# A change to a kernel

A Trainium2 kernel in raw Bass. Each change is traced through the code before it is run; then its result is given, and at the end why.

## The inputs

From the reference program:

~~~python
D_MODEL = 1024
BATCH = 1
SEQ = 1024
DEPTH = 2
N_MIXERS = 3
POOL_WINDOWS = (2, 4, 8, 16)
POOL_GROUPS = len(POOL_WINDOWS)
POOL_GROUP_DIM = D_MODEL // POOL_GROUPS
SGU_CHUNK = 128
SGU_WIDTH = D_MODEL
SGU_HEAD_DIM = 128
SGU_HEADS = SGU_WIDTH // SGU_HEAD_DIM
MLA_HEADS = 16
MLA_Q_LORA = 256
MLA_KV_LORA = 128
MLA_NOPE = 128
MLA_ROPE = 64
MLA_V = 128
ROPE_THETA = 10000.0
Q_BLOCK = 128
D_FF = 4 * D_MODEL
RMS_EPS = 1e-6
LN_EPS = 1e-5
MAX_POS_OFFSET = 4096
N_POOL_LAYERS = len(range(0, DEPTH, N_MIXERS))
N_SGU_LAYERS = len(range(1, DEPTH, N_MIXERS))
N_MLA_LAYERS = len(range(2, DEPTH, N_MIXERS))
DEPTH_2 = 1
GRID_W = 64
HEAD_DIM = 64
D_MIX = D_MODEL
A_HEADS = 8
A_KV_HEADS = 2
B_HEADS = 8
A_WIDTH = A_HEADS * HEAD_DIM
A_KV_WIDTH = A_KV_HEADS * HEAD_DIM
B_WIDTH = B_HEADS * HEAD_DIM
SPLITS = (A_WIDTH, A_KV_WIDTH, A_KV_WIDTH, A_WIDTH, B_WIDTH, B_WIDTH, B_WIDTH, B_WIDTH)
D_IN = sum(SPLITS)
AXIS_DIM = HEAD_DIM // 2
ROPE_PAIRS = AXIS_DIM // 2
def setup_inputs(seed=0):
    out = dict(first_inputs(seed))
    for name, value in second_inputs(seed + 1).items():
        if name != "x":
            out[name + "_2"] = value
    return out
def setup_inputs(seed=0):
    import zlib
    import numpy as np
    out = dict(_drawn_inputs(seed))
    spreads = {}
    factors = {'sgu_ln_g': 4.222,
     'sgu_ln_b': 8.0,
     'sgu_b_s': 2.808,
     'norm_gain_2': 8.0,
     'q_norm_a_2': 8.0,
     'k_norm_a_2': 8.0,
     'na_rpb_2': 35.89,
     'final_norm_gain_2': 7.776}
    for name, (base, spread) in spreads.items():
        noise = np.random.default_rng([zlib.crc32(name.encode()), seed]).standard_normal(out[name].shape)
        drawn = base * np.exp(spread * noise) if base else spread * noise
        out[name] = __import__('jax').numpy.asarray(drawn.astype(out[name].dtype))
    for name, factor in factors.items():
        out[name] = (out[name] * factor).astype(out[name].dtype)
    return out
~~~

## The kernel

This version passes the check below. Parts that the changes do not touch are left out, as marked.

~~~python
import concourse.bass as bass
import numpy as np
from concourse import mybir
F32 = mybir.dt.float32
F32R = mybir.dt.float32r
ALU = mybir.AluOpType
ACT = mybir.ActivationFunctionType
AX_X = mybir.AxisListType.X
P = 128
S = 1024
D = 1024
KT = D // P
NH = 2
H = S // NH
# ... lines 15 to 21 left out
A_BANKS, D_BANKS = 2, 4
# ... lines 23 to 43 left out
    first = [min(max(r - NKH // 2, 0), ROWS - NKH) for r in (2 * qt, 2 * qt + 1)]
# ... lines 45 to 63 left out
    def add(self, **more):
        for name, k in more.items():
            self.n[name] += k
# ... lines 67 to 71 left out
    def loads(self, n, first=0, ahead=0):
# ... lines 73 to 89 left out
def build(nc, x_in, cols_in, const_in, ada_w, pool_w, sgu_in, sgu_ws, sgu_bs, sgu_out, w1, w2,
# ... lines 91 to 110 left out
    both = sb("both", [P, 4])
# ... lines 112 to 125 left out
    TA = sb("TA", [P, 2, H])
    TB = sb("TB", [P, 2, H])
    SQ = sb("SQ", [P, 2, H])
    NB = sb("NB", [P, 4, H], at=t_at)
    SUM = sb("SUM", [P, H])
    acc_at = top[0] = t_at + 16 * S
    acc = sb("acc", [P, D])
    SUM2 = sb("SUM2", [P, H], at=m_at)
    Vhi = sb("Vhi", [P, 2, KT, P], F32R, at=t_at)
    Vlo = sb("Vlo", [P, 2, KT, P], F32R, at=t_at + 4 * 2 * S)
    ws = sb("ws", [P, KT, P], at=acc_at)
    bs = sb("bs", [P, KT, P])
    WShi = sb("WShi", [P, 2, P], F32R)
    WSlo = sb("WSlo", [P, 2, P], F32R)
    V = sb("V", [P, KT, D], at=m_at)
    bstat = sb("bstat", [P, KT, 2, 6], at=t_at)
    mv = sb("mv", [P, KT, 2])
    vstd = sb("vstd", [P, KT])
    vrs = sb("vrs", [P, KT])
    PW = sb("PW", [P, UNIT], at=m_at + 32 * S)
    PO = sb("PO", [P, KT, S], at=h_at + 4 * KT * S)
    XSQ = sb("XSQ", [P, 4, S], at=t_at)
    PAD = 16
    PH = sb("PH", [P, 2, PAD + S], at=m_at + 4 * H)
    PS = sb("PS", [P, 2, PAD + S], at=m_at + 4 * H + 8 * (PAD + S))
    PG = sb("PG", [P, KT, S], at=h_at)
    PF = sb("PF", [P, 16], at=m_at + 4 * H + 24 * (PAD + S) )
    acc2 = sb("acc2", [P, D], at=m_at + 28 * S)
    w_at = m_at + 32 * S
    rows = sb("rows", [1, 2, D], at=w_at + 4 * UNIT)
    row2 = sb("row2", [1, 1, D], at=w_at + 12 * UNIT + 4 * D)
    window = sb("window", [P, 4])
    shift = sb("shift", [P, KT])
    QX = nc.dram_tensor("q_heads", (2, 16, HD, S), F32).ap()
    KX = nc.dram_tensor("k_heads", (2, 12, HD, S), F32).ap()
    VX = nc.dram_tensor("v_heads", (12, S, 2, HD), F32).ap()
    NF, NI = 14 * GRID, 9 * GRID
    BX = nc.dram_tensor("position_bias", (8, P, NF + NI), F32).ap()
    OH = sb("OH", [P, SLOTS, H], F32R, at=m_at)
    OL = sb("OL", [P, SLOTS, H], F32R, at=m_at + 4 * SLOTS * H)
    copies = [sb(f"TA{i}", [P, H], at=x_at + at * S) for i, at in enumerate((20, 22, 24, 30, 12))]
    squared = [sb(f"TB{i}", [P, H], at=t_at + at * S) for i, at in enumerate((4, 6, 10, 12))]
    rope = sb("rope", [P, 2, S], at=acc_at)
    QN = sb("QN", [P, 2, H], at=x_at + 8 * S)
    RT = sb("RT", [P, 2, H], at=x_at + 12 * S)
    COS = sb("COS", [P, 2, H], at=t_at)
    RF = sb("RF", [P, 2, H], at=x_at + 16 * S)
    HR = sb("HR", [P, 2, 8])
    HX = sb("HX", [P, 4, P], at=t_at + 8 * S)
    VF = sb("VF", [P, NH, H], at=x_at + 26 * S)
    qg8 = sb("qg8", [P, 2])
    QS = sb("QS", [P, 2, S], F32R, at=m_at)
    KH = sb("KH", [P, 2, S], F32R, at=m_at + 8 * S)
    KL = sb("KL", [P, 2, S], F32R, at=m_at + 16 * S)
    VT = sb("VT", [P, 2, QT, P], F32R, at=m_at + 24 * S)
    spare = 1 - LAST_SLOT
    bias = (sb("bias0", [P, NF + NI], at=w_at + 4 * UNIT * spare), sb("bias1", [P, NF + NI], at=w_at + 4 * UNIT * (2 + spare)))
    mask = sb("mask", [P, NF + NI], at=acc_at + 9 * S // 2)
    W4hi = sb("W4hi", [P, 2, UNIT], F32R, at=m_at)
    W4lo = sb("W4lo", [P, 2, UNIT], F32R, at=m_at + 8 * UNIT)
    SC = sb("biased", [P, 2, NI], at=t_at + 8 * S)
    PE_ = sb("probs", [P, 2, S], at=t_at)
    neg_max = sb("neg_max", [P, 4])
    top_score = sb("top_score", [P, 2])
    den = sb("den", [P, 4])
    rden = sb("rden", [P, 4])
    PTh = sb("PTh", [P, 2, QT, H], F32R, at=h_at)
    PTl = sb("PTl", [P, 2, QT, H], F32R, at=h_at + 4 * KT * S)
    OT = sb("OT", [P, 2, H], at=acc_at - 7 * S // 2)
    OS = sb("OS", [P, 2, H], at=acc_at + S // 2)
    x_saved = nc.dram_tensor("x_saved", (D, S), F32).ap()
    PS_ALL = nc.alloc_psum_tensor("banks", [P, 8, H], F32)
    A, Dn, B6, B7 = PS_ALL[:, 0:2, :], PS_ALL[:, 2:6, :], PS_ALL[:, 6, :], PS_ALL[:, 7, :]
    SB_, TP, OB = PS_ALL[:, 0:4, :], PS_ALL[:, 4:6, :], PS_ALL[:, 6:8, :]
    def col(name):
        a, b = COLS[name]
        return cols[:, a:b]
    def con(name):
        a, b = CONST[name]
        return const[:, a:b]
    def half(hf):
        return slice(hf * H, (hf + 1) * H)
    def value_bank(c, t):
        return PS_ALL[:, ((0, 1, 3, 4, 5, 6, 7, 2), (0, 1, 3, 4, 5, 2, 0, 1))[c][t], :]
    def up_bank(i, first):
        return PS_ALL[:, (0, 1, 3, 4)[i] if first else i % A_BANKS, :]
    def stats(hf):
        return (B6, A[:, 1, :])[hf]
    def pair_of(hf, v):
        return stats(hf)[:, 0:8].rearrange("p (t v) -> p v t", v=2)[:, v, :]
    def tile(order, i):
        return (i // KT, i % KT) if order == "down" else (i % 4 // 2, 2 * (i // 4) + i % 2)
    def sums(order, hf):
        return SUM if order == "down" or hf == 0 else SUM2
    def adds(order, i):
        return sum(1 <= tile(order, n)[1] < summed(order) for n in range(i + 1))
    def summed(order):
        return KT - 2 if order == "pooled" else KT - 1
    def pooled_bank(n):
        return PS_ALL[:, (2, 3, 4, 5, 7, 6, 1, 2, 3, 4, 5, 7, 2, 3, 4, 5)[n], :]
    def complete(order, hf):
        return KT * (hf + 1) if order == "down" else 14 + 2 * hf
    def pooled_tile(n):
        return KT - 2 - n // 2 * 2 + n % 2
    def mod_columns(cc):
        return Dn[:, 0, cc * KT:cc * KT + KT] if cc < 2 else A[:, 0, cc * KT:cc * KT + KT]
    def row_bank(cc, h):
        return PS_ALL[0:1, (2, 4, 0)[cc] + h, :]
    def last_weights(c):
        if c < 2:
            slot = LAST_SLOT if c == 0 else 1 - LAST_SLOT
            return Whi[:, slot, :], Wlo[:, slot, :]
        return W4hi[:, c - 2, :], W4lo[:, c - 2, :]
    def head_bank(r):
        return PS_ALL[:, (0, 3, 4, 5)[r] if r < 4 else r % A_BANKS, :]
    def chain_steps(r, middle=False):
        if middle:
            return {5: (2,), 6: (4,)}.get(r, ())
        return {0: (), 1: (), 2: (), 3: (0,), 4: (1,), 5: (3,), 6: (5,)}.get(r, (r - 1,))
    def half_of(r):
        return r % 4 // 2 if r < 8 else r - 8
    sem = nc.alloc_semaphore
    cols_loaded, const_loaded = sem("cols_loaded"), sem("const_loaded")
    x_loaded = [sem(f"x_loaded{k}") for k in range(KT)]
    stage_in = [sem(f"stage_filled{i}") for i in range(STAGES)]
    unit_done = sem("unit_done")
    w_hi = sem("weight_hi")
    a_ready, a_free = sem("a_ready"), sem("a_free")
    d_ready, d_free = sem("d_ready"), sem("d_free")
    tb_ready = sem("tb_ready")
    ta_ready = sem("ta_ready")
    hi_done, lo_done = sem("hi_done"), sem("lo_done")
    sq_done, sum_done, stat_done = sem("square_done"), sem("sum_done"), sem("stat_done")
    g_sq_ready = sem("g_sq_ready")
    std_ready, both_ready, std1_ready = sem("std_ready"), sem("both_ready"), sem("std1_ready")
    x_rescaled = sem("x_rescaled")
    r1_own, r1_ready = sem("r1_own"), sem("r1_ready")
    rstd_own, rstd_ready = sem("rstd_own"), sem("rstd_ready")
    x_sum, x_std, x_rstd = sem("x_sum"), sem("x_std"), sem("x_rstd")
    row_ready, row_copied = sem("row_ready"), sem("row_copied")
    x_paired, x_spread = sem("x_paired"), sem("x_spread")
    own_window, shift_ready = sem("own_window"), sem("shift_ready")
    pooled_g = sem("pooled_scaled")
    pool_w_loaded = sem("pool_w_loaded")
    ada_half, ada_sum, mod_done = sem("ada_half"), sem("ada_sum"), sem("mod_done")
    dve_own, c_ready, set_ready = sem("dve_own"), sem("c_ready"), sem("set_ready")
    gain_ready = sem("gain_ready")
    ws_loaded, ws_masked, bs_ready = sem("ws_loaded"), sem("ws_masked"), sem("bs_ready")
    x_stored, x_back, x_back_first = sem("x_stored"), sem("x_back"), sem("x_back_first")
    x_home = [sem(f"x_home{hf}") for hf in range(NH)]
    bs_own, row_sum = sem("bs_own"), sem("row_sum")
    v_std, v_norm = sem("v_std"), sem("v_norm")
    mixed_own = sem("mixed_own")
    x_scaled = sem("x_scaled")
    slot_stored = [sem(f"slot_stored{i}") for i in range(SLOTS)]
    out_hi, out_lo = sem("slot_hi"), sem("slot_lo")
    rope_loaded, bias_built = sem("rope_loaded"), sem("bias_built")
    head_copied, ss_ready, sd_done = sem("head_copied"), sem("head_sums"), sem("head_std")
    hx_own, hx_done, hs_ready, cos_done = sem("hx_own"), sem("hx_done"), sem("hs_ready"), sem("cos_done")
    qn_done, rot_ready, rf_done = sem("head_normed"), sem("head_rotated"), sem("roped")
    qk_loaded = [sem(f"qk_loaded{i}") for i in range(2)]
    v_loaded = [sem(f"v_loaded{i}") for i in range(2)]
    bias_loaded = [sem(f"bias_loaded{i}") for i in range(2)]
    bias_masked, mask_loaded, bias_added = sem("bias_masked"), sem("mask_loaded"), sem("bias_added")
    s_ready, max_done, exp_done = sem("s_ready"), sem("max_done"), sem("exp_done")
    rd_done, probs_scaled = sem("rd_done"), sem("probs_scaled")
    sums_seen = sem("sums_seen")
    pad_zeroed, window_zeroed = sem("pad_zeroed"), sem("window_zeroed")
    t_ready, th_done, tl_done = sem("t_ready"), sem("th_done"), sem("tl_done")
# ... lines 295 to 322 left out
    def walk(eng, parts):
        do = {**dict.fromkeys(STEPS, nothing), **parts}
        T = Tally()
# ... lines 326 to 351 left out
        def norm(which, order="down"):
            do["norm"](T, which, order)
            count_norm(which == 4, order)
# ... lines 355 to 362 left out
        T.add(q=KT)
        do["pool"](T)
        T.add(u=21, ada=8, mod=4, w=2, c=1, b=16, g=1, d=16)
# ... lines 366 to 407 left out
        T.add(sp=1)
# ... lines 409 to 411 left out
        T.add(a=1)
        split(src_values(1, 0))
        do["values"](T, 0, range(1, 8))
        T.add(a=7)
        split(src_values(1, 1))
        do["values"](T, 1, range(5))
        T.add(a=5)
        split(src_in(sgu_in, 0))
        do["values"](T, 1, range(5, 8))
        T.add(a=3, c=4)
# ... lines 422 to 432 left out
        T.add(h=2 * KT)
# ... lines 434 to 441 left out
        T.add(sp=1)
        norm(4)
        ahead = [src_in(w_in2, c) for c in range(1, 13)] + [src_in(w_out2, c) for c in range(4)]
        for T.lead in range(2):
            do["ahead"](T, ahead[T.lead])
        T.lead = 2
# ... lines 448 to 452 left out
        T.add(c=-1)
        do["v_a"](T)
        T.add(a=2, c=1)
        step("silu", nxt(3), dict(a=4), 0)
        stores("vals", 0, P, P)
        T.add(d=8, o=8, ol=8)
# ... lines 459 to 486 left out
        T.add(x=2 * KT, d=16, h=2 * KT)
# ... lines 488 to 490 left out
    def load_head(eng, T, kind, i, e, what, ahead=0):
# ... lines 492 to 517 left out
    with block:
# ... lines 519 to 790 left out
        def _(act):
# ... lines 792 to 825 left out
            def norm_hi(T, which, n):
                hf, k = n // KT, n % KT
                shift = 0.0 if which == 4 else mod[:, which // 2, (which % 2) * 3 * KT + k:(which % 2) * 3 * KT + k + 1]
# ... lines 829 to 883 left out
            def norm(T, which, order):
                if order != "down":
                    deviation(T, order, 0)
                else:
                    norm_hi(T, which, 2)
                deviation(T, order, 1, which == 4)
                for n in range(3 if order == "down" else 0, 2 * KT):
                    norm_hi(T, which, n)
# ... lines 892 to 997 left out
            def head_std(r):
                if r >= 0:
                    act.wait_ge(ss_ready, r + 1)
                    reach(act, hx_own, r - 1)
                    nc.scalar.activation(HR[:, r % 2, :], Dn[:, 0, 0:8], ACT.Sqrt, scale=1.0 / HD,
# ... lines 1003 to 1007 left out
            def plain(T, what, head):
                for i in range(4):
                    slot = slot_for(T, i)
                    act.wait_ge(d_ready, T("d", i + 1))
                    nc.scalar.activation(OH[:, slot, :], Dn[:, i, :], ACT.Copy,
# ... lines 1013 to 1020 left out
            def vals(T, head, at, n, tokens=range(QT)):
                for i in tokens:
                    slot = slot_for(T, i)
                    act.wait_ge(d_ready, T("d", i + 1))
                    nc.scalar.activation(OH[:, slot, 0:n], Dn[:, i % 4, 0:n], ACT.Copy).then_inc(out_hi, 1)
# ... lines 1026 to 1081 left out
        def _(dve):
# ... lines 1083 to 1122 left out
            def make_gain(T, which):
                if which == 4:
# ... lines 1125 to 1130 left out
                l, sc = which // 2, (which % 2) * 3 * KT + KT
                dve.wait_ge(mod_done, T("mod"))
                nc.vector.scalar_tensor_tensor(out=gain[:, which, :], in0=mod[:, l, sc:sc + KT], scalar=1.0,
                                               in1=col(("mix_g", "mlp_g")[which % 2] + str(l)), op0=ALU.add,
# ... lines 1135 to 1237 left out
            def norm_scaled(T, which, n):
# ... lines 1239 to 1243 left out
                nc.vector.scalar_tensor_tensor(out=NB[:, n % 4, :], in0=X[:, k, half(hf)],
                                               scalar=gain[:, which, k:k + 1], in1=(B7, Dn[:, 0, :])[hf],
                                               op0=ALU.mult, op1=ALU.mult).then_inc(tb_ready, 1)
            def norm_lo(T, which, n):
                hf, k = n // KT, n % KT
                shift = 0.0 if which == 4 else mod[:, which // 2, (which % 2) * 3 * KT + k:(which % 2) * 3 * KT + k + 1]
# ... lines 1250 to 1262 left out
            def norm(T, which, order):
                begun = 3 if order == "down" else 0
                if not begun:
                    make_gain(T, which)
                    invert(T, 0)
                for n in range(begun, 2 * KT + 2):
                    if n == begun + 2:
                        invert(T, 1, which == 4)
                    if n < 2 * KT:
                        norm_scaled(T, which, n)
                    if n >= 2:
                        norm_lo(T, which, n - 2)
# ... lines 1275 to 1278 left out
            def add_to_x(T, gate, then, split_at=()):
                for hf in range(NH):
                    for k in range(KT):
# ... lines 1282 to 1287 left out
                        nc.vector.scalar_tensor_tensor(out=X[:, k, half(hf)], in0=Dn[:, i % D_BANKS, :],
# ... lines 1289 to 1326 left out
            def mix(T, j):
                for h in range(2):
                    head = 2 * j + h
                    for hf in range(NH):
# ... lines 1331 to 1334 left out
                        bank = Dn[:, i % D_BANKS, :]
# ... lines 1336 to 1369 left out
            def last(T):
                for i in range(2 * KT):
# ... lines 1372 to 1381 left out
                    nc.vector.tensor_tensor(X[:, k, half(hf)], Dn[:, i % D_BANKS, :], X[:, k, half(hf)],
# ... lines 1383 to 1391 left out
            def scaled(T, n):
# ... lines 1393 to 1395 left out
                nc.vector.scalar_tensor_tensor(out=X[:, k, half(hf)], in0=X[:, k, half(hf)],
                                               scalar=col("final2")[:, k:k + 1], in1=(B7, Dn[:, 0, :])[hf],
                                               op0=ALU.mult, op1=ALU.mult).then_inc(x_scaled, 1)
            def project(T, j, gate, first, then=None):
# ... lines 1400 to 1403 left out
                for i in range(4):
                    hf, k = i // 2, FT * j + i % 2
                    dve.wait_ge(d_ready, T("d", i + 1))
                    nc.vector.scalar_tensor_tensor(out=X[:, k, half(hf)], in0=Dn[:, i, :], scalar=gate[:, k:k + 1],
# ... lines 1408 to 1457 left out
            def plain(T, what, head):
                for i in range(4):
                    slot = (T.n["o"] + i) % SLOTS
                    dve.wait_ge(out_hi, T("o", i + 1))
                    nc.vector.scalar_tensor_tensor(out=OL[:, slot, :], in0=Dn[:, i, :],
# ... lines 1463 to 1469 left out
            def vals(T, head, at, n):
                for i in range(QT):
                    slot = (T.n["o"] + i) % SLOTS
                    dve.wait_ge(out_hi, T("o", i + 1))
                    nc.vector.tensor_tensor(OL[:, slot, 0:n], Dn[:, i % 4, 0:n], OH[:, slot, 0:n].bitcast(F32),
# ... lines 1475 to 1547 left out
        def _(pe):
# ... lines 1549 to 1581 left out
                stat(T, hf, SQ[:, i % 2, :], False, True)
            def both_stats(T, i):
                hf, k = tile("down", i)
                pe.wait_ge(sq_done, T("q", i + 1))
                pe.wait_ge(g_sq_ready, 2)
                stat(T, hf, SQ[:, i % 2, :], k == 0, k == KT - 1, g_sq[:, k, :])
            def spread(T, hf, bank):
                pe.wait_ge(rstd_own, T("n", hf + 1))
                if T.n["n"] == 0:
                    pe.wait_ge(const_loaded, 16)
                along_columns(bank).then_inc(rstd_ready, 1)
            def along_columns(bank, values=rstd):
                for t in range(4):
                    ins = nc.tensor.matmul(bank[:, t * P:(t + 1) * P], values[:, t:t + 1].broadcast_to([P, P]),
                                           con("ident"), start=True, stop=True)
                return ins
            def completed(T, i, then):
                if i == 2:
                    reach(pe, mod_done, T("mod"))
                    reach(pe, std_ready, T("n"))
                if then == 4 and i >= 2:
                    both_stats(T, i - 2)
                elif i == 9:
                    first_seven(T, "down", 0)
                elif i == 10:
                    eighth(T, "down", 0)
                if i == 12:
                    reach(pe, tb_ready, T("b"))
                    spread(T, 0, B7)
            def ada_rows(u):
                cc, q = u // 4, u % 4
                if u == 0:
                    pe.wait_ge(c_ready, 1)
                if u == 8:
                    pe.wait_ge(x_std, 2)
                pe.wait_ge(stage_in[u % STAGES], 16 * (u // STAGES + 1))
                for k in range(2):
                    for h in range(2):
                        ins = nc.tensor.matmul(row_bank(cc, h), c_act[:, 2 * q + k:2 * q + k + 1],
                                               stage[:, u % STAGES, k * D + h * H:k * D + (h + 1) * H],
                                               start=q + k == 0, stop=q + k == 4)
                        if q == 3 and k == 1 and h == 0:
                            ins.then_inc(row_ready, 1)
                ins.then_inc(unit_done, 1)
            def turn_rows(cc):
                pe.wait_ge(row_copied, 2 * cc + 2)
                row = rows[0:1, cc] if cc < 2 else row2[0:1, 0]
                for j in range(KT):
                    ins = nc.tensor.matmul(mod_columns(cc)[:, j:j + 1], row[:, j * P:(j + 1) * P], ones[0:1, 0:1],
                                           start=True, stop=True)
                return ins
            def opening(T):
                for m in range(4):
                    pe.wait_ge(x_paired, m + 1)
                    for hf in range(NH):
                        for t in range(4):
                            at = hf * H + t * P
                            ins = nc.tensor.matmul(stats(hf)[:, t:t + 1], XSQ[:, 2 * m % 4, at:at + P], ones[:, 0:1],
                                                   start=m == t == 0, stop=m == t == 3)
                        ins.then_inc(x_sum, 1)
                pe.wait_ge(const_loaded, 16)
                for hf, bank in enumerate((B7, B6)):
                    pe.wait_ge(x_rstd, hf + 1)
                    for t in range(4):
                        ins = nc.tensor.matmul(bank[:, t * P:(t + 1) * P], std1[:, hf, t:t + 1].broadcast_to([P, P]),
                                               con("ident"), start=True, stop=True)
                    ins.then_inc(x_spread, 1)
                for u in range(9):
                    ada_rows(u)
                turn_rows(0)
                turn_rows(1).then_inc(ada_sum, 1)
            def norm(T, which, order):
                if which == 4:
                    both_stats(T, 14)
                    both_stats(T, 15)
                elif order == "pooled":
                    pooled_stats(T, 1)
                else:
                    first_seven(T, order, 1)
                    eighth(T, order, 1)
# ... lines 1662 to 1669 stand in the diff
                    hf, d, n = i // 2, i % 2, 4 * j + i
                    reach(pe, d_free, n - 6 if n < 12 else n - 4)
                    if n == 4:
                        pe.wait_ge(tb_ready, 2 * KT)
                    for kk in range(2):
                        pe.wait_ge(pooled_g, 2 * j + kk + 1)
                        w = (2 * g + kk) * 2 * P + d * P
                        ins = nc.tensor.matmul(pooled_bank(n), PW[:, w:w + P], PG[:, 2 * g + kk, half(hf)],
                                               start=kk == 0, stop=kk == 1)
                    ins.then_inc(d_ready, 1)
            def pooled_stats(T, hf):
                pe.wait_ge(sum_done, T("s", adds("pooled", 9 + 2 * hf)))
                stat(T, hf, sums("pooled", hf), True, False)
                for i in (12 + 2 * hf, 13 + 2 * hf):
                    pe.wait_ge(sq_done, T("q", i + 1))
                    stat(T, hf, SQ[:, i % 2, :], False, i % 2 == 1)
            def pool(T):
                for u in (9, 10, 11):
                    ada_rows(u)
                pe.wait_ge(pool_w_loaded, 16)
                pe.wait_ge(mod_done, 1)
                pool_group(T, 0)
                turn_rows(2).then_inc(ada_sum, 1)
                pool_group(T, 1)
                T.add(u=16, mod=2)
                mods(T, 0, 3)
                T.add(u=-16, mod=-2)
                pool_group(T, 2)
                pool_group(T, 3)
                T.add(u=20, mod=3)
                mods(T, 0, 4, acc2)
                T.add(u=-20, mod=-3)
                pooled_stats(T, 0)
            def up(T, par, first=False):
                pe.wait_ge(unit_done, T("uc"))
                for hf in range(NH):
                    if first:
                        for k in range(KT):
# ... lines 1708 to 1713 stand in the diff
                        for k in range(KT):
                            tile_of_up(T, hf, f, k, False)
            def tile_of_up(T, hf, f, k, first):
                ins = product(up_bank(hf * FT + f, first), weights(T, k * UC + f * P),
                              (Hhi[:, k, half(hf)], Hlo[:, k, half(hf)]), k == 0, k == KT - 1)
                if k == KT - 1:
                    ins.then_inc(a_ready, 1)
            def down(T, gate, par, ahead, then=None):
                pe.wait_ge(unit_done, T("uc"))
                for hf in range(NH):
                    for k in range(KT):
                        i = hf * KT + k
                        reach(pe, d_free, T("d", i - D_BANKS + 1))
                        for f in range(FT):
                            if i == 0:
                                pe.wait_ge(lo_done, T("h", -ahead))
                            ins = product(Dn[:, i % D_BANKS, :], weights(T, f * D + k * P),
                                          (Mhi[:, par, f, half(hf)], Mlo[:, par, f, half(hf)]), f == 0, f == FT - 1)
                        ins.then_inc(d_ready, 1)
                        if then is not None:
                            completed(T, i, then)
            def spatial(T):
                pe.wait_ge(ws_masked, KT)
                pe.wait_ge(a_free, T("a", -8))
                for g, bank in enumerate((B6, B7)):
                    ins = nc.tensor.matmul(bank, ones[:], ws[:, 4 * g:4 * g + 4, :], start=True, stop=True)
                ins.then_inc(row_sum, 1)
            def values(T, c, tokens):
                if tokens[0] > 0:
                    return
                a0 = T.n["c"] % 2
                if c == 0:
                    pe.wait_ge(unit_done, T("u", -1))
                    value_part(T, 0, 0, range(4), a0, True)
                    value_part(T, 0, 0, range(4, 8), a0)
                    pe.wait_ge(unit_done, T("u"))
                    value_part(T, 0, 1, range(8), 1 - a0)
                    return
                for part in range(2):
                    tokens = range(4 * part, 4 * part + 4)
                    pe.wait_ge(unit_done, T("u", -1))
                    value_part(T, 1, 0, tokens, a0)
                    pe.wait_ge(unit_done, T("u"))
                    value_part(T, 1, 1, tokens, 1 - a0)
# ... lines 1758 to 1763 stand in the diff
                        if c == 0 and t == 7:
                            pe.wait_ge(tb_ready, T("b"))
                        if c == 1:
                            pe.wait_ge(a_free, T("a", (t if t < 5 else t + 2) - 7))
                    if c == 0:
                        pe.wait_ge(lo_done, T("h", KT * (t // 4) + k + 1 - 2 * KT))
                    bank, tok, w = value_bank(c, t), slice(t * P, (t + 1) * P), slice(k % 4 * H, (k % 4 + 1) * H)
                    nc.tensor.matmul(bank, Hhi[:, k, tok], Whi[:, slot, w], start=k == 0, stop=False)
                    nc.tensor.matmul(bank, Hhi[:, k, tok], Wlo[:, slot, w], start=False, stop=False)
                    ins = nc.tensor.matmul(bank, Hlo[:, k, tok], Whi[:, slot, w], start=False, stop=k == KT - 1)
                    if k == KT - 1:
                        ins.then_inc(a_ready, 1)
            def mix(T, j):
                for h in range(2):
                    pe.wait_ge(lo_done, T("h", 2 * h - 2))
                    for hf in range(NH):
                        i = 2 * h + hf
                        reach(pe, d_free, T("d", i - D_BANKS + 1))
                        for n in range(4):
                            ins = product(Dn[:, i, n * P:(n + 1) * P], (Vhi[:, h, 4 * hf + n, :], Vlo[:, h, 4 * hf + n, :]),
                                          (WShi[:, h, :], WSlo[:, h, :]), True, True)
                        ins.then_inc(d_ready, 1)
            def project(T, j, gate, first, then=None):
                pe.wait_ge(unit_done, T("uc"))
                for i in range(4):
                    hf, f = i // 2, i % 2
                    reach(pe, d_free, T("d", i - D_BANKS + 1))
                    for k in range(KT):
                        if first and f == 0:
                            pe.wait_ge(lo_done, T("h", hf * KT + k + 1 - 2 * KT))
                        ins = product(Dn[:, i, :], weights(T, k * UC + f * P),
                                      (Hhi[:, k, half(hf)], Hlo[:, k, half(hf)]), k == 0, k == KT - 1)
                    ins.then_inc(d_ready, 1)
                    if then is not None and 4 * j + i == 14:
                        reach(pe, std_ready, T("n"))
                        pe.wait_ge(bs_ready, KT)
                        first_seven(T, "project", 0)
                    if then is not None and 4 * j + i == 15:
                        eighth(T, "project", 0)
            def last_part(T, i, first, after):
                hf, k = i // KT, i % KT
                hi, lo = last_weights(k // FT)
                for n in range(first, after):
                    kk = LAST_SPLIT[n]
                    at = kk * UC + k % FT * P
                    if k == 0:
                        pe.wait_ge(lo_done, T("h", hf * KT + n + 1))
                    ins = product(Dn[:, i % D_BANKS, :], (hi[:, at:at + P], lo[:, at:at + P]),
                                  (Hhi[:, kk, half(hf)], Hlo[:, kk, half(hf)]), n == 0, n == KT - 1)
                return ins
            def last(T):
                for i in range(2 * KT):
                    if i % 2 == 0 and i < KT:
                        pe.wait_ge(unit_done, T("u", i // 2 - 3))
                    reach(pe, d_free, T("d", i - D_BANKS + 1))
                    last_part(T, i, 2 if i == 0 else 0, KT).then_inc(d_ready, 1)
                    if i == 0:
                        pe.wait_ge(r1_own, 1)
                        for hf in range(NH):
                            along_columns(A[:, hf, :], std1[:, hf, :]).then_inc(r1_ready, 1)
                    if i == 2:
                        reach(pe, std_ready, T("n"))
                    if i == 9:
                        pe.wait_ge(os_done, T("vg"))
                        first_seven(T, "down", 0)
                    if i == 10:
                        eighth(T, "down", 0)
                    if i == 12:
                        spread(T, 0, B7)
                pe.wait_ge(x_rescaled, 2 * KT)
                first_seven(T, "down", 1)
                eighth(T, "down", 1)
                spread(T, 1, Dn[:, 0, :])
            def heads(T, what, j, nf):
                pe.wait_ge(unit_done, T("uc"))
                if T.n["r"] == 0:
                    return first_heads(T)
                for i in range(2 * nf):
                    hf, f, r = i // nf, i % nf, T.n["r"] + i
                    reach(pe, a_free, T("a", {4: -3, 5: -4}.get(r, i - 1)))
                    for k in range(KT):
                        head_tile(T, r, hf, f, k)
                        if k == 3:
                            head_steps(T, chain_steps(r, middle=True))
                    head_steps(T, chain_steps(r))
            def first_heads(T):
                pe.wait_ge(d_free, T("d"))
                for hf in range(NH):
                    for k in range(KT):
                        pe.wait_ge(lo_done, T("h", hf * KT + k + 1 - 2 * KT))
# ... lines 1854 to 1862 stand in the diff
                              (Hhi[:, k, half(hf)], Hlo[:, k, half(hf)]), k == 0, k == KT - 1)
                if k == KT - 1:
                    ins.then_inc(a_ready, 1)
            def head_steps(T, steps):
                for n in steps:
                    head_sum(T, n)
                    head_spread(n - 1)
                    rotate(n - 2)
            def head_sum(T, r):
                if r >= 0:
                    pe.wait_ge(a_free, r + 1 + T.n["a"] - T.n["r"])
                    if r == 0:
                        pe.wait_ge(tb_ready, T("b"))
                    reach(pe, sd_done, r)
                    for t in range(4):
                        ins = nc.tensor.matmul(Dn[:, 0, 2 * t:2 * t + 2], squared[r % len(squared)][:, t * P:(t + 1) * P],
                                               con("pairs")[:, 0:P:HD], start=True, stop=True)
                    ins.then_inc(ss_ready, 1)
            def head_spread(r):
                if r >= 0:
                    pe.wait_ge(hx_done, r + 1)
                    reach(pe, qn_done, r)
                    for t in range(4):
                        ins = nc.tensor.matmul(B6[:, t * P:(t + 1) * P], HX[:, t, :], con("ident"),
                                               start=True, stop=True)
                    ins.then_inc(hs_ready, 1)
            def rotate(r):
                if r >= 0:
                    pe.wait_ge(qn_done, r + 1)
                    reach(pe, rf_done, r)
                    nc.tensor.matmul(B7, con("rot"), QN[:, r % 2, :], start=True, stop=True).then_inc(rot_ready, 1)
            def plain(T, what, head):
                project(T, 0, None, False)
            def v_a(T):
                for hf in range(NH):
                    reach(pe, a_free, T("a", hf - A_BANKS + 1))
                    for k in range(KT):
                        ins = product(A[:, hf, :], weights(T, k * UC + P),
                                      (Hhi[:, k, half(hf)], Hlo[:, k, half(hf)]), k == 0, k == KT - 1)
                    ins.then_inc(a_ready, 1)
                    if hf == 0:
                        head_sum(T, 9)
                    head_spread(8 + hf)
                    rotate(7 + hf)
            def silu(T, j):
                if j > 0:
                    return up(T, 0)
                pe.wait_ge(unit_done, T("uc"))
                for i in range(4):
                    hf, f = i // FT, i % FT
                    reach(pe, a_free, T("a", i - A_BANKS + 1))
                    for k in range(KT):
                        tile_of_up(T, hf, f, k, False)
                    if i == 0:
                        rotate(9)
                        pe.wait_ge(sd_done, 10)
                    if i < 2:
                        turn_values(T, i)
            def turn_values(T, hf):
                pe.wait_ge(a_free, T("a", hf - 1))
                for t in range(4):
                    reach(pe, d_free, T("d", 4 * hf + t - D_BANKS + 1))
                    nc.tensor.transpose(Dn[:, t, 0:P], VF[:, hf, t * P:(t + 1) * P], con("ident")).then_inc(d_ready, 1)
            def vals(T, head, at, n):
                pe.wait_ge(unit_done, T("uc"))
                c = T.n["c"] % 2
                for i in range(QT):
                    reach(pe, d_free, T("d", i - D_BANKS + 1))
                    tok, bank = slice(i * P, (i + 1) * P), Dn[:, i % D_BANKS, 0:n]
                    for k in range(KT):
                        w = slice(k * UC + at, k * UC + at + n)
                        nc.tensor.matmul(bank, Hhi[:, k, tok], Whi[:, c, w], start=k == 0, stop=False)
                        nc.tensor.matmul(bank, Hhi[:, k, tok], Wlo[:, c, w], start=False, stop=False)
                        ins = nc.tensor.matmul(bank, Hlo[:, k, tok], Whi[:, c, w], start=False, stop=k == KT - 1)
                    ins.then_inc(d_ready, 1)
            def scores(T, u, kind, n, before):
                e, qt = u // QT, u % QT
                k0 = 0 if kind == "A" else neighbourhood(qt)[0] * GRID
                if qt == 0:
                    pe.wait_ge(qk_loaded[e], T.loads(6 * 16))
# ... lines 1943 to 2032 left out
    both = np.concatenate([full.reshape(P, -1), inner.reshape(P, -1)], axis=1)
# ... lines 2034 to 2067 left out
~~~

## The check

Each version is built for the chip and then run in the instruction-level simulator with its race detector on. The run must end, and the outputs must be finite and agree with the reference within bounds. A version can fail by a data race, a semaphore race, a deadlock, NaN or inf, wrong values, a read of memory that it has not written, or a refusal by the build. The simulator fills memory that was never written with NaN and refuses most reads of bytes that still belong to an earlier tile.

## Change 1, to the kernel above

~~~diff
--- before.py
+++ after.py
@@ -1662,8 +1662,10 @@
                 if order != "down":
                     pe.wait_ge(tb_ready, T("b"))
                     spread(T, 0, B7)
-                if which != 4:
-                    spread(T, 1, Dn[:, 0, :])
+            def second_spread(T):
+                T.add(n=-2)
+                spread(T, 1, Dn[:, 0, :])
+                T.add(n=2)
             def pool_group(T, j):
                 g = 3 - j
                 for i in range(4):
@@ -1708,6 +1710,8 @@
                             pe.wait_ge(lo_done, T("h", hf * KT + k + 1 - 2 * KT))
                             for f in range(FT):
                                 tile_of_up(T, hf, f, k, True)
+                            if hf == 0 and k == 2:
+                                second_spread(T)
                         continue
                     for f in range(FT):
                         reach(pe, a_free, T("a", hf * FT + f - A_BANKS + 1))
@@ -1758,6 +1762,8 @@
             def value_part(T, c, kh, tokens, slot, k_first=False):
                 ks = range(4 * kh, 4 * kh + 4)
                 for t, k in [(t, k) for k in ks for t in tokens] if k_first else [(t, k) for t in tokens for k in ks]:
+                    if k_first and (t, k) == (0, 3):
+                        second_spread(T)
                     if k == 0:
                         if c == 0 and t == 6:
                             pe.wait_ge(tb_ready, T("b", -KT))
@@ -1854,9 +1860,7 @@
                         for f in range(FT):
                             head_tile(T, hf * FT + f, hf, f, k)
                         if hf == 0 and k == 2:
-                            T.add(n=-2)
-                            spread(T, 1, Dn[:, 0, :])
-                            T.add(n=2)
+                            second_spread(T)
                 head_steps(T, chain_steps(3))
             def head_tile(T, r, hf, f, k):
                 ins = product(head_bank(r), weights(T, k * UC + f * P),
~~~

### Trace

1. The hunks in order.
 - `norm` on PE: `if which != 4: spread(T, 1, Dn[:, 0, :])` goes. A helper `second_spread` takes its place: `T.add(n=-2)`, the same spread, `T.add(n=2)`. It touches `rstd_own`, `rstd_ready`, `rstd` and bank 2 (`Dn[:, 0, :]`).
 - `up(first=True)`: `second_spread(T)` after `hf == 0 and k == 2`. Its neighbours write `up_bank` 0, 1 (hf 0) and 3, 4 (hf 1).
 - `value_part`: `second_spread(T)` in front of `(t, k) == (0, 3)` when `k_first`. Its neighbours write `value_bank(0, t)`: 0, 1, 3, 4 for t = 0..3.
 - `first_heads`: the three inline lines become the helper.

2. Is every second spread still issued once per norm? Norm 4 had its spread in `first_heads` and keeps it. `value_part(T, 0, 0, range(4), a0, True)` is the only `k_first` call, and `ks` is `range(0, 4)` there, so (0, 3) occurs once, after 12 (t, k) pairs. `up` with `first` issues it once. The call sites that pass `first` to `up` are left out; they presumably follow the norms 1 and 3. The three-line form is the one `first_heads` already used after `count_norm`, so `spread` waits for the same `rstd_own` count, provided that `count_norm`, left out, adds 2 for the other norms too. The old call ran before `count_norm` with no correction, which agrees with that.

3. Can the later spread deadlock? DVE's `norm` reaches `norm_scaled(8)`, the first user of the second spread, at loop n = 8. Before that it has run `norm_lo(5)` at n = 7. PE in front of the spread needs `lo_done` for k = 0, 1, 2 only: `norm_lo(2)` runs at n = 4. `invert(T, 1)` runs at n = 2 (begun 0) or n = 5 (begun 3), needing PE's half-1 statistics, which PE's `norm` issues before any of this. No cycle: PE waits on tiles 0..2 and `rstd_own`, and DVE waits on the spread at tile 8 only.

4. Is bank 2 free at the new moment? In `up` the open accumulations are in banks 0 and 1; in the values, 0, 1, 3, 4; in the heads, 0 and 3. Bank 2 takes t = 7 later, behind `pe.wait_ge(tb_ready, T("b"))`, when all scaled tiles are done. The spread's `start=True` clears bits of its own bank only, as the Trainium skill's PSUM page states, so open groups elsewhere survive. This closes.

5. What did the removed block order? The old spread made PE wait for `rstd_own`, hence for the half-1 inversion, hence for the read of the half-1 statistics, before any following product. Those statistics are in `stats(1)`, which is `A[:, 1, :]`, bank 1. PE's `norm` ends by writing them: `first_seven(T, order, 1)` and `eighth(T, order, 1)`, or `pooled_stats(T, 1)`. The next writer of bank 1 must now be ordered behind their reader by something else. The question for each site: which wait does it?

6. `up` after a norm with order "pooled" or "project". There `begun = 0`. DVE's loop: n = 0 and 1 scale; n = 2 runs `invert(T, 1, ...)`, then `norm_scaled(2)`, then `norm_lo(0)`. Bank 1 is first written for k = 0, f = 1, after `lo_done` for tile 0. That increment follows `invert(T, 1)` on DVE's FIFO queue, and the inversion needs the deviation taken from bank 1. Likewise ACT runs `deviation(T, order, 1, ...)` before `norm_hi` of tile 0. Ordered; this closes.

7. `first_heads` after norm 4, order "down". `head_bank` gives (0, 3, 4, 5) for r = 0..3, so bank 1 is not written in that stretch. This closes, and no wait is needed for it.

8. The values after norm 2. The mixer of the second layer follows the `down` of the first layer's MLP, so the order is the default "down"; the `norm(2)` line itself is left out. Now `begun = 3`. DVE inside `norm`: n = 3 runs `norm_scaled(3)`, `norm_lo(1)`; n = 4 runs `norm_scaled(4)`, `norm_lo(2)`; n = 5 runs `invert(T, 1, ...)`, then `norm_scaled(5)`, `norm_lo(3)`. Tile 0's `norm_lo` is already over before the loop starts. ACT runs `norm_hi(T, which, 2)`, then `deviation(T, order, 1, ...)`, then `norm_hi` from 3.

9. PE at the same place: `eighth(T, order, 1)` into bank 1, `pe.wait_ge(unit_done, T("u", -1))`, then t = 0, k = 0 into bank 0 behind `lo_done` of tile 0, then t = 1, k = 0 into bank 1 with `start=True`. The wait on that second write is `T("h", KT * 0 + 0 + 1 - 2 * KT)`, tile 0 again. Tile 0's high and low parts both precede the half-1 deviation on ACT and the half-1 inversion on DVE. The `k == 0` branch holds other waits for t = 6, t = 7 and c == 1 only, so none applies to t = 1.

10. Does k = 1 or 2 help? Their tiles' `norm_hi` and `norm_lo` also precede `deviation(…, 1)` and `invert(T, 1)`; only tile 3 would be ordered, and `second_spread` stands at exactly k = 3. The bank-1 write is eight instructions' worth of pairs earlier, at pair (1, 0). So between the reader of `stats(1)` and three matmuls of t = 1, k = 0 nothing printed gives an order. Between `eighth` and that write PE has only the three matmuls of t = 0.

11. Could `unit_done` order it? The units awaited here are weight units split ahead; their splitter is left out. The unit used here is one before the last (`T("u", -1)`), and nothing printed ties its increment to the deviation. The body of `deviation` is left out too, but the deviation of half 1 has no other source than `stats(1)`.

12. What would follow from the overlap? The Trainium skill's PSUM page says that a TensorE write and a ScalarE or VectorE read of one bank and quadrant at once is a collision. In any order, the statistics in columns 0..3 may be overwritten by value products first. On a detector that asks for an order, the pair is a race whatever the timing.

13. Remaining places. `rstd` is read later than before, but the next norm's inversion is far behind. Bank 6 (`stats(0)`) is t = 5, and bank 7 is t = 6 behind `tb_ready`; the half-0 deviation precedes tile 0. These close.

14. Weighing: spread counts, bank 2 and progress hold; `up` and the heads are ordered. The values after norm 2 write bank 1 with only tile 0's wait, while the half-1 statistics there may still be unread. The forecast is a data race in PSUM, met first at t = 1, k = 0. The remaining doubt is an unseen order through `unit_done`.

Verdict before the run: it fails with a data race (chance of passing: 17 in 100).

### Result

The version failed with a data race.

~~~text
PsumBankConflict: PSUM bank conflict (core 0): Activation READ(banks) and the earlier PE WRITE(banks) both use PSUM bank 1, partitions 0-31, and nothing orders them: the earlier instruction is PE instruction #3358 and engine Activation is only synchronized with PE instructions through #3340.
Prior Instruction I-10173 :  PE Matmult out=[dt.float32@banks_set+512:[[4096, 128], [1, 512]]] in=[dt.float32r@Whi_68_set+2560:[[4096, 128], [1, 512]], dt.float32r@Hlo_65_set+1152:[[8192, 128], [1, 128]]] start_tensor_calc=False stop_tensor_calc=False tile_size=(128, 128) tile_position=(0, 0) 
Current Instruction I-2512 : ACT Activation wait:S[rstd_own]>=3 out=[dt.float32@std_58_set:[[4, 128], [1, 4]]] in=[dt.float32@banks_set+512:[[4096, 128], [1, 4]], dt.float32@epsc_52_set:[[3, 128], [1, 1]], 0.0009765625, 0] func=ActivationFunctionType.Sqrt  update:S[std_ready]++1
~~~

## Trying a fix

Steps 9 and 10 found it. PE #3358, at Hlo offset 1152 (t = 1, k = 1), wrote bank 1; Activation I-2512, the half-1 deviation, is ordered only behind PE #3340. PE must await that read's `std_ready` increment before t = 1, k = 0; other sites are ordered.

~~~diff
--- before.py
+++ after.py
@@ -1766,4 +1766,6 @@
                         second_spread(T)
                     if k == 0:
+                        if k_first and t == 1:
+                            pe.wait_ge(std_ready, T("n"))
                         if c == 0 and t == 6:
                             pe.wait_ge(tb_ready, T("b", -KT))
~~~

The reader increments `std_ready` on completion, so the wait puts every bank-1 value product behind it. With `n` counted past norm 2, `T("n")` should be 4, the half-1 increment, as `completed` uses it. ACT needs only statistics and the first spread, both already issued by PE, so no cycle appears. The later second spread stays. Remaining risk: the left-out counting, or another order that the removed early wait supplied. Chance of passing: 88 in 100.

The patched version passed the check.

The pass confirms that the `std_ready` wait orders the pair and brings no deadlock; the patched version was not run on a chip. It cures the fault and keeps the later spread; PE now waits before t = 1, k = 0 until the deviation's read has completed. "PE must await" is too strong: `second_spread` before (1, 0) would also order it. "ACT needs only statistics and the first spread" omits DVE's `rstd_own`. The count rested on the left-out `count_norm`.

## Why change 1 failed

The first write to a PSUM bank and quadrant has to be ordered behind another engine's last read of what they held. Before the change, the removed spread's wait on `rstd_own` held PE until the half-1 statistics had been read and inverted.

The deciding rule is the message's, and the Trainium skill's PSUM page agrees: two engines on one bank and quadrant at once collide, and the reader mostly gets wrong data. A run on a chip could go wrong too (not run), as the statistics could also be overwritten first.

The trace in hindsight. Steps 8 to 10 decided it: order "down", tiles 0 to 2 ahead of the half-1 read, t = 1 in bank 1.

Step 10 is false in "eight instructions' worth of pairs earlier": counted from 0, (1, 0) is pair 1 and (0, 3) is pair 12, so it is 11 pairs, or 33 matmuls. The verdict does not lean on it.

Two smaller slips change nothing either. Step 3 leaves out the `unit_done` waits that PE also meets in front of the moved spread; the patched version shows no deadlock there. Step 5 says that PE's `norm` ends by writing the half-1 statistics; for orders other than "down" the half-0 spread into bank 7 still follows, and norm 4 writes them with `both_stats`.

The message names the k = 1 write, not the k = 0 one of step 14; both lie in the same unordered stretch.

Step 8 took the order of norm 2 from left-out lines, step 11 could not see the splitter behind `unit_done`, and step 2 presumed the `up` call sites. The result settles the first two: the PE write ran ahead of the half-1 read, and the message says that nothing orders them. The patched version also confirms the moved spread in bank 2, in the simulator.

To carry over. When a wait-carrying instruction is moved later past PSUM writes, list which banks its wait protected, and check at each call site, per norm order, whether a wait left in front of the first write to such a bank comes after the bank's reader.
